# A change to a kernel

A Trainium2 kernel in Tile. Each change is traced through the code before it is run; then its result is given, and at the end why.

## The inputs

From the reference program:

~~~python
D_MODEL = 1024
BATCH = 1
SEQ = 512
DEPTH = 1
CHUNK = 64
N_HEADS_A = 4
HEAD_DIM_A = 64
WIDTH_A = N_HEADS_A * 2 * HEAD_DIM_A
Q_BLOCK = 128
N_HEADS_B = 8
HEAD_DIM_B = 64
WIDTH_B = N_HEADS_B * HEAD_DIM_B
N_PREV_CHUNKS = 8
REL_CLIP = 128
IN_COLS = 3 * WIDTH_A + 3 * WIDTH_B + 2 * D_MODEL
N_EXPERTS = 32
TOP_K = 4
D_FF = 1024
SWIGLU_ALPHA = 1.702
SWIGLU_LIMIT = 7.0
EXPERT_BLOCK = 128
DEEPNORM_ALPHA = (2 * DEPTH) ** 0.25
DEEPNORM_BETA = (8 * DEPTH) ** -0.25
LN_EPS = 1e-5
HEAD_DIM = D_MODEL // 16
NSA_HEADS = 6
NSA_KV_GROUPS = 2
NSA_HPG = NSA_HEADS // NSA_KV_GROUPS
CMP_BLOCK = 32
CMP_STRIDE = 16
CMP_HIDDEN = 2 * HEAD_DIM
SLC_BLOCK = 64
SLC_TOPN = 16
WINDOW = 512
NSA_QBLOCK = 64
FORCE_BONUS = 1000.0
NEG_BIG = -1e30
LB_FLOOR = 1e-30
SB_HEADS = 4
SB_QBLOCK = 128
HG_HEADS = 6
HG_KDIM = HEAD_DIM
HG_VDIM = HEAD_DIM
HG_CHUNK = 64
NUM_BUCKETS = 32
MAX_DISTANCE = 128
D_NSA = NSA_HEADS * HEAD_DIM
D_KV = NSA_KV_GROUPS * HEAD_DIM
D_SB = SB_HEADS * HEAD_DIM
def setup_inputs(seed=0):
    out = dict(first_inputs(seed))
    for name, value in second_inputs(seed + 1).items():
        if name != "x":
            out[name + "_2"] = value
    return out
def setup_inputs(seed=0):
    import zlib
    import numpy as np
    out = dict(_drawn_inputs(seed))
    spreads = {}
    factors = {'b_gate': 8.0,
     'lambda_q1': 24.477,
     'lambda_k1': 3.869,
     'lambda_q2': 4.906,
     'lambda_k2': 6.718,
     'subln_w': 5.452,
     'rel_bias': 8.0,
     'w_branch_b': 3.459,
     'b_router': 8.0,
     'b_exp_in': 8.0,
     'b_exp_out': 8.0,
     'cmp_pos_2': 8.0,
     'w_ck1_2': 5.547,
     'w_ck2_2': 5.529,
     'hg_norm_w_2': 5.943,
     'rel_bias_2': 5.089,
     'ln_b_2': 2.667}
    for name, (base, spread) in spreads.items():
        noise = np.random.default_rng([zlib.crc32(name.encode()), seed]).standard_normal(out[name].shape)
        drawn = base * np.exp(spread * noise) if base else spread * noise
        out[name] = jnp.asarray(drawn.astype(out[name].dtype))
    for name, factor in factors.items():
        out[name] = (out[name] * factor).astype(out[name].dtype)
    return out
~~~

## The kernel

This version passes the check below. Parts that the changes do not touch are left out, as marked.

~~~python
from contextlib import ExitStack
import numpy as np
import concourse.bacc as bacc
import concourse.bass as bass
import concourse.mybir as mybir
import concourse.tile as tile
from concourse._compat import with_exitstack
from concourse.bass_utils import run_bass_kernel_spmd
F32 = mybir.dt.float32
FR = mybir.dt.float32r
BF = mybir.dt.bfloat16
I32 = mybir.dt.int32
U32 = mybir.dt.uint32
AF = mybir.ActivationFunctionType
OP = mybir.AluOpType
AX = mybir.AxisListType
NEG = -1.0e30
ALPHA = 2.0 ** 0.25
NS, NH = 17, 10
LL = 6, 1
CE = 24
LP = 1
SM = 4
XO = "g0123"
MA, ME, MP, MV = 8, 14, 24, 34
HO, HI = 6, 3
W2 = 25
L2 = 1, 1
WC = 3
PV = (0,)
YS = ()
QT = "S"
MB = 0
SE = 12
PG = ()
FI = -1
RP = 1
HP = 50
F1, F2, F3 = "svpbqc", "h", "z"
WS, WN, WZ = 34, 78, 50
ZO = 3, 0, 1, 4, 2
FL, FS, FB = 9, 2, 0
AE = 29
RQ, LQ, S2 = 0, 0, 1
PO = (0, 1, 8, 12)
HK = (4, 5)
GE = 2
NL = "aAzZxyvw"
CH = "zZ"
P2 = 0
PB = 0
LE = 1
PS = (3,)
HF = 160
GX = 10
OL, OS, OL2, OS2, OE = 1, 1, 6, 0, 20
PK = [(k, i) for k in range(3) for i in range(4) if k < 2 or i]
GMAX = 7.0 * (1.0 + float(np.tanh(7.0 * 0.851)))
def f(ap):
    return ap.bitcast(F32)
def mix_in(main, fill, nm, nf):
    i = j = 0
    for _ in main:
        i += 1
        while j * nm < i * nf:
            j += 1
            if next(fill, 1):
                break
    for _ in fill:
        pass
def weave(*gs):
    gs = [[0.0, 1.0 / n, g] for g, n in gs]
    while gs:
        x = min(gs, key=lambda x: x[0])
        x[0] += x[1]
        if next(x[2], 1):
            gs.remove(x)
        else:
            yield
class K:
    def __init__(self, tc, ctx, a, out, dbg):
        self.tc, self.nc, self.a, self.out, self.dbg = tc, tc.nc, a, out, dbg
        E = ctx.enter_context
        self.const = E(tc.tile_pool(name="const", bufs=1))
        self.S = E(tc.tile_pool(name="S", bufs=NS))
        self.W = E(tc.tile_pool(name="W", bufs=2))
        self.P = E(tc.tile_pool(name="P", bufs=2, space=bass.MemoryType.PSUM))
        self.D = E(tc.tile_pool(name="D", bufs=1, space=bass.MemoryType.DRAM))
        self.n = self.nsc = 0
        self.ws_init()
    def uid(self, s):
        self.n += 1
        return f"{s}_{self.n}"
    def slot(self, shape, dt=FR, name="s", tag=None):
        small = tag == "H" if tag else int(np.prod(shape[1:])) <= 1024
        return self.S.tile(shape, dt, name=self.uid(name), tag="H" if small else "S", bufs=NH if small else NS)
    def ps(self, shape, tag, bufs):
        return self.P.tile(shape, F32, name=self.uid(tag), tag=tag, bufs=bufs)
    def mm(self, shape=(128, 512)):
        return self.ps(list(shape), "mm", 4)
    def tp(self, shape=(128, 4, 128)):
        return self.ps(list(shape), "tp", 2)
    def sc(self, shape=(128, 512)):
        return self.ps(list(shape), "sc", 2)
    def scm(self):
        self.nsc += 1
        return self.mm() if SM and self.nsc % SM == 0 else self.sc()
    def w(self, shape, dt, tag, bufs=2):
        return self.W.tile(shape, dt, name=self.uid(tag), tag=tag, bufs=bufs)
    def mm3(self, out, l, r, start, stop, **kw):
        (lh, ll), (rh, rl) = l, r
        mm = self.nc.tensor.matmul
        mm(out, lh, rh, start=start, stop=False, **kw)
        mm(out, lh, rl, start=False, stop=False, **kw)
        mm(out, ll, rh, start=False, stop=stop, **kw)
    def mm3s(self, ops, start, stop):
        for x, y in ((0, 0), (0, 1), (1, 0)):
            for out, l, r in ops:
                self.nc.tensor.matmul(out, l[x], r[y], start=start and x == y, stop=stop and x == 1)
    def split(self, src, hi, lo, scale=1.0, eng=None):
        nc = self.nc
        nc.scalar.activation(hi, src, AF.Copy, scale=scale)
        if scale == 1.0:
            (eng or nc.vector).tensor_tensor(lo, src, f(hi), op=OP.subtract)
        else:
            nc.vector.scalar_tensor_tensor(lo, src, scale, f(hi), op0=OP.mult, op1=OP.subtract)
    def ws_init(self):
        self.plan, self.raws, self.ready = [], [], []
        self.ws_ld = self.ws_sp = self.ws_used = 0
        self.look_l, self.look_s = 2, 1
        self.ws_cap = self.moe_at = 1 << 30
    def ws_add(self, shape, *pieces, joint=False, extra=False):
        self.plan.append((shape, pieces, joint, extra))
    def ws_cols(self, w, c0, n):
        w3 = w.rearrange("(k p) c -> p k c", p=128)[:, :, c0:c0 + n]
        self.ws_add([128, w3.shape[1], n], (lambda r: r, w3))
    def ws_pump(self, nl, ns):
# ... lines 138 to 146 left out
        while self.ws_sp < min(ns, self.ws_ld):
# ... lines 148 to 158 left out
            self.ws_sp += 1
    def ws_get(self):
        i = self.ws_used
        self.ws_used += 1
        self.ws_pump(i + 1 + self.look_s + self.look_l, i + 1 + self.look_s)
        r = self.ready[i]
        self.ready[i] = None
        return r
    def gb(self, g, b):
        t = self.slot([128, 2, 1024], F32, "gb")
        for i, n in enumerate((g, b)):
            ap = self.a[n]
            self.nc.sync.dma_start(t[:, i, :], bass.AP(tensor=ap.tensor, offset=ap.offset, ap=[[0, 128], [1, 1024]]))
        return t[:, 0, :], t[:, 1, :]
    def consts(self):
        nc, c = self.nc, self.const
        t = self.w([128, 512], I32, "s")
        nc.gpsimd.iota(t[:, :128], pattern=[[1, 128]], base=0, channel_multiplier=-1)
        self.ident = c.tile([128, 128], F32, name="ident")
        nc.vector.tensor_scalar(self.ident, t[:, :128], 0.0, None, op0=OP.is_equal)
        self.ones = c.tile([128, 128], F32, name="ones")
        nc.vector.memset(self.ones, 1.0)
        self.eps = c.tile([128, 1], F32, name="eps")
        nc.vector.memset(self.eps, 1e-5)
        self.mhalf = c.tile([128, 8], F32, name="mhalf")
        nc.vector.memset(self.mhalf, -0.5)
    def dists(self):
        nc = self.nc
        self.dist = self.slot([128, 512], F32, "dist")
        t2 = self.w([128, 512], I32, "s")
        nc.gpsimd.iota(t2, pattern=[[1, 512]], base=-384, channel_multiplier=-1)
        nc.scalar.activation(self.dist, t2, AF.Abs)
    def ln(self, x, g, b, out, kind, pool=1):
# ... lines 192 to 209 left out
        for i, sl in enumerate(sls):
            nc.scalar.activation(out[:, sl], x[:, sl], AF.Identity, scale=r[:, 1:2], bias=r[:, 2:3])
            nc.vector.tensor_tensor(out[:, sl], out[:, sl], g[:, sl], op=OP.mult)
            (nc.gpsimd if i < pool else nc.vector).tensor_tensor(out[:, sl], out[:, sl], b[:, sl], op=OP.add)
    def transp(self, src, i, hi, lo):
        nc = self.nc
        for g in range(2):
            tp = self.tp()
            for k in range(4):
                nc.tensor.transpose(tp[:, k, :], src[:, (4 * g + k) * 128:(4 * g + k + 1) * 128], self.ident)
            self.split(tp, hi[g][:, :, i * 128:(i + 1) * 128], lo[g][:, :, i * 128:(i + 1) * 128])
    def block1(self):
# ... lines 222 to 225 left out
        xT = [xs[i // 2][:, i % 2, :] for i in range(4)]
# ... lines 227 to 234 left out
        def gate_cols(n):
            jj, t, x = n // 4, n // 2 % 2, n % 2
            self.ws_cols(w_in, 3072 + t * 1024 + jj * 256 + 128 * x, 128)
# ... lines 238 to 262 left out
        hd = self.D.tile([512, 1024], F32, name="hd")
# ... lines 264 to 271 left out
        def proj_t(ps, w, c):
            for k in range(8):
                self.mm3(ps, (w[0][:, k, c:c + 128], w[1][:, k, c:c + 128]), rt(k), k == 0, k == 7)
                yield
# ... lines 276 to 297 left out
        def scores(qk, i, biases):
            kl = (i + 1) * 128
            sc = [self.sc() for _ in range(2)]
            q = slice(i * 128, i * 128 + 128)
            ps = [slice(0, 64), slice(64, 128)]
            self.mm3s([(sc[s][:, :kl], (qk[p, 0, 0, q], qk[p, 0, 1, q]), (qk[p, 1, 0, :kl], qk[p, 1, 1, :kl]))
                       for s, p in enumerate(ps)], True, True)
            return [self.softmax_exp(sc[s], kl, biases[s][:, 512 - kl:]) for s in range(2)]
# ... lines 306 to 314 left out
            def finish(i, p0):
                self.pT(p0, i, aT[:, i, :])
                yield
                self.pv(o, i, lambda kt: vt[:, kt, vc], aT[:, i, :])
# ... lines 319 to 357 left out
            def finish(i, ps):
                for s, p0 in enumerate(ps):
                    self.pT(p0, i, aTs[s][:, i, :])
                yield
                for s in range(2):
                    self.pv(o[64 * s:64 * s + 64], i, lambda kt: vt[:, kt, vc[s]], aTs[s][:, i, :])
                    yield
# ... lines 365 to 380 left out
        def gate(n):
            jj, t, x = n // 4, n // 2 % 2, n % 2
            if n % 4 == 0:
                gts[jj] = self.slot([128, 2, 2, 512], F32, "gt")
            ps = self.mm()
            yield from proj_t(ps, self.ws_get(), 0)
            j = 8 * t + 2 * jj + x
            nc.scalar.activation(gts[jj][:, t, x, :], ps, AF.Tanh, scale=0.5, bias=hbg[:, j:j + 1])
# ... lines 389 to 409 left out
        def fill(u):
            if u < 7:
                yield from unit_proj(u + 1)
            for n in range(u, GX if u == 7 else u + 1):
                yield from gate(n)
# ... lines 415 to 426 left out
        for _ in first:
# ... lines 428 to 432 left out
        sub = c.tile([128, 1], F32, name="sub")
        nc.scalar.dma_start(sub, a["subln_w"].rearrange("(p o) -> p o", o=1))
        bgate = c.tile([128, 16], F32, name="bgate")
        nc.scalar.dma_start(bgate, a["b_gate"])
        lamj = self.w([128, 512], F32, "s")[:, :64]
        lams = c.tile([128, 4], F32, name="lams")
# ... lines 439 to 442 left out
        nlam = c.tile([128, 1], F32, name="nlam")
        nc.vector.scalar_tensor_tensor(nlam, lams[:, 1:2], -0.2, lams[:, 0:1], op0=OP.add, op1=OP.subtract)
        nc.vector.tensor_scalar(sub, sub, 0.8, None, op0=OP.mult)
        hbg = c.tile([128, 16], F32, name="hbg")
        nc.vector.tensor_scalar(hbg, bgate, 0.5, None, op0=OP.mult)
        for u in range(8):
            if u == 2:
                rbd = self.D.tile([128, 8, 384], F32, name="rbd")
                nrb0 = c.tile([128, 8], F32, name="nrb0")
# ... lines 452 to 487 left out
        h1d = self.D.tile([512, 1024], F32, name="h1d")
        self.h1d = h1d
        def sink(i, h1):
            if not S2:
                yield
            tk = slice(128 * i, 128 * i + 128)
            nc.scalar.dma_start(h1d[tk, :], h1)
            if self.dbg == "h1":
                nc.sync.dma_start(self.out[tk, :], h1)
            self.route_t(i, h1)
            if S2:
                yield
            self.route(i)
        hs = [self.slot([128, 1024], F32, "hr") for _ in range(4)]
        self.out_proj(mTh, mTl, hd, hs, "ln1_g", "ln1_b", sink, "aA")
    def moe_plan(self):
        a = self.a
        self.moe_at = len(self.plan)
        def w_in(e):
            for k in range(8):
                n = 1024 if e == 0 and k in HK else 2048
                for c in range(0, 2048, n):
                    self.ws_add([128, n], (lambda r: r, a["w_exp_in"][e, k * 128:(k + 1) * 128, c:c + n]),
                                extra=n == 1024)
        def w_out(e):
            for k in range(4):
                self.ws_add([128, 2, 1024], (lambda r: r, a["w_exp_out"][e, k * 256:(k + 1) * 256, :]
                                             .rearrange("(k p) c -> p k c", p=128)))
        for e in range(31):
            w_in(e)
            if e:
                w_out(e - 1)
        w_out(30)
        w_in(31)
        w_out(31)
    def moe_consts(self):
# ... lines 524 to 526 left out
        self.br = c.tile([128, 32], F32, name="br")
        ap = a["b_router"]
        nc.scalar.dma_start(self.br, bass.AP(tensor=ap.tensor, offset=ap.offset, ap=[[0, 128], [1, 32]]))
        it = self.w([128, 512], I32, "s")
        nc.gpsimd.iota(it[:, :128], pattern=[[1, 128]], base=1, channel_multiplier=0)
        self.iota1 = c.tile([128, 128], F32, name="iota1")
        nc.vector.tensor_copy(self.iota1, it[:, :128])
        self.iota32 = c.tile([128, 32], F32, name="iota32")
        nc.vector.tensor_scalar(self.iota32, self.iota1[:, :32], -1.0, None, op0=OP.add)
        it = self.w([128, 512], I32, "s")
        nc.gpsimd.iota(it[:, :128], pattern=[[1, 128]], base=0, channel_multiplier=-1)
        self.tri = c.tile([128, 128], BF, name="tri")
        nc.vector.tensor_scalar(self.tri, it[:, :128], 0.0, None, op0=OP.is_gt)
        self.onesb = c.tile([128, 128], BF, name="onesb")
        nc.vector.memset(self.onesb, 1.0)
        self.pidx = c.tile([128, 1], F32, name="pidx")
        nc.vector.tensor_scalar(self.pidx, it[:, 0:1], -1.0, None, op0=OP.mult)
        self.pbig = c.tile([128, 1], F32, name="pbig")
        nc.vector.tensor_scalar(self.pbig, self.pidx, 4096.0, None, op0=OP.add)
        self.pidx1 = c.tile([128, 1], F32, name="pidx1")
        nc.vector.tensor_scalar(self.pidx1, self.pidx, 1.0, None, op0=OP.add)
        e64 = c.tile([64, 32], FR, name="e64")
        for i in range(2):
            sl = slice(32 * i, 32 * i + 32)
            nc.vector.tensor_copy(e64[sl, :], self.ident[sl, sl])
        self.e64 = e64
        self.selb = c.tile([128, 4, 32], BF, name="selb")
        self.posm = c.tile([128, 4, 32], F32, name="posm")
        self.V = c.tile([128, 4, 32, 6], BF, name="V")
        for i in range(4):
            nc.vector.memset(self.V[:, i, :, 1], 128.0 * i - 4096.0)
        self.gate_in, self.hx = {}, {}
        self.G = c.tile([128, 4, 32], F32, name="G")
        self.ybuf = self.D.tile([2048, 1024], F32, name="ybuf")
        self.identb = c.tile([128, 128], BF, name="identb")
        nc.vector.tensor_copy(self.identb, self.ident)
    def oh4(self, ixf):
        oh = self.w([128, 4, 32], F32, "oh4", 1)
        self.nc.vector.tensor_tensor(oh, self.iota32[:, None, :].to_broadcast([128, 4, 32]),
                                     ixf[:, :, None].to_broadcast([128, 4, 32]), op=OP.is_equal)
        return oh
    def route_t(self, i, h1):
        nc = self.nc
        hx = self.hx[i] = self.slot([128, 8, 128], F32, "hx")
        for g in range(2):
            tp = self.tp()
            for k in range(4):
                nc.tensor.transpose(tp[:, k, :], h1[:, (4 * g + k) * 128:(4 * g + k + 1) * 128], self.ident)
            nc.scalar.copy(hx[:, 4 * g:4 * g + 4, :], tp)
    def route(self, i):
        nc, hx = self.nc, self.hx.pop(i)
        ps = self.sc()
        for k in range(8):
            nc.tensor.matmul(ps[:, :32], hx[:, k, :], self.wr[:, k, :], start=k == 0, stop=k == 7)
# ... lines 581 to 584 left out
        ix = self.w([128, 8], U32, "ix")
# ... lines 586 to 588 left out
        oh = self.oh4(ixf)
# ... lines 590 to 601 left out
    def gates_of(self, i):
        nc = self.nc
        mx, ixf = self.gate_in.pop(i)
        nm = self.w([128, 1], F32, "nm")
        nc.vector.tensor_scalar(nm, mx[:, 0:1], -1.0, None, op0=OP.mult)
        g4 = self.w([128, 4], F32, "g4")
        sm = self.w([128, 1], F32, "gsm")
        nc.scalar.activation(g4, mx[:, 0:4], AF.Exp, bias=nm, accum_out=sm)
        nc.vector.reciprocal(sm, sm)
        nc.vector.tensor_scalar(g4, g4, sm, None, op0=OP.mult)
        oh = self.oh4(ixf)
        nc.vector.tensor_tensor(oh, oh, g4[:, :, None].to_broadcast([128, 4, 32]), op=OP.mult)
        nc.vector.tensor_reduce(out=self.G[:, i, :], in_=oh.rearrange("p j e -> p e j"), axis=AX.X, op=OP.add)
        self.split3(self.G[:, i, :], self.V[:, i, :, 3:6])
    def split3(self, src, dst):
        nc = self.nc
        r = self.w([128, 32], F32, "sp3")[:, :src.shape[1]]
        nc.vector.tensor_copy(dst[:, :, 0], src)
        nc.vector.tensor_tensor(r, src, dst[:, :, 0], op=OP.subtract)
        nc.vector.tensor_copy(dst[:, :, 1], r)
        nc.vector.tensor_tensor(dst[:, :, 2], r, dst[:, :, 1], op=OP.subtract)
    def moe_bias(self):
        nc, a = self.nc, self.a
        self.bin = self.slot([64, 2048], FR, "bin")
        for c in range(2):
            sl = slice(1024 * c, 1024 * c + 1024)
            raw = self.slot([64, 1024], F32, "braw")
            for i in range(2):
                nc.gpsimd.dma_start(raw[32 * i:32 * i + 32, :], a["b_exp_in"][:, sl])
            nc.scalar.activation(self.bin[:, sl], raw, AF.Copy)
            nc.vector.tensor_tensor(raw[32:64, :], raw[32:64, :], f(self.bin[32:64, sl]), op=OP.subtract)
            nc.scalar.activation(self.bin[32:64, sl], raw[32:64, :], AF.Copy)
    def moe_xg(self):
        xg = self.slot([128, 2, 1024], F32, "xg")
        self.xg = [xg[:, i, :] for i in range(2)]
        for x in self.xg:
            self.nc.gpsimd.memset(x, 0.0)
    def plane_zero(self):
        nc = self.nc
        z = self.slot([128, 1024], F32, "z0")
        nc.gpsimd.memset(z, 0.0)
        for i in range(4):
            nc.scalar.dma_start(self.ybuf[1536 + 128 * i:1664 + 128 * i, :], z)
    def acc_load(self):
        nc = self.nc
        self.acc = [self.slot([128, 2, 1024], F32, "acc") for _ in range(2)]
        bout = self.slot([32, 1024], F32, "bout")
        nc.gpsimd.dma_start(bout, self.a["b_exp_out"])
        for i in range(4):
            nc.gpsimd.dma_start(self.acc[i // 2][:, i % 2, :], self.h1d[128 * i:128 * i + 128, :])
        return bout
    def acc_bias(self, bout):
        nc = self.nc
        for i in range(4):
            tp = self.tp()
            nc.tensor.transpose(tp[:32, 0, :], self.G[:, i, :], self.ident)
            gT = self.w([32, 128], F32, "gT", 1)
            nc.scalar.copy(gT, tp[:32, 0, :])
            for n in range(2):
                pb = self.sc()
                nsl = slice(512 * n, 512 * n + 512)
                nc.tensor.matmul(pb, gT, bout[:, nsl], start=True, stop=True)
                av = self.acc[i // 2][:, i % 2, nsl]
                nc.vector.scalar_tensor_tensor(av, av, ALPHA, pb, op0=OP.mult, op1=OP.add)
    def onehot(self, e):
        oh = self.w([128, 4, 128], BF, "oh", 1)
        self.nc.vector.tensor_tensor(oh, self.iota1[:, None, :].to_broadcast([128, 4, 128]),
                                     self.posm[:, :, e:e + 1].to_broadcast([128, 4, 128]), op=OP.is_equal)
        return oh
    def moe_index(self, e, gates=True):
        oh, V = self.onehot(e), [self.V[:, i, e, :] for i in range(4)]
        return self.slots_of(oh, V), self.gates_at(oh, V) if gates else None
    def slots_of(self, oh, V):
        nc = self.nc
        ps = self.tp()
        for i in range(4):
            nc.tensor.matmul(ps[:, 0, :3], oh[:, i, :], V[i][:, 0:3], start=i == 0, stop=i == 3)
        ixf = self.w([128, 2], F32, "sxf")
        nc.vector.tensor_reduce(out=ixf[:, 1:2], in_=ps[:, 0, 0:3], axis=AX.X, op=OP.add)
        nc.vector.tensor_reduce(out=ixf[:, 0:1], in_=ps[:, 0, 0:2], axis=AX.X, op=OP.add)
        ix = self.w([128, 2], I32, "sx", 6)
        nc.vector.tensor_scalar(ix, ixf, self.pbig, None, op0=OP.add)
        return ix.bitcast(U32)
    def gates_at(self, oh, V):
        nc = self.nc
        ps = self.tp()
        for i in range(4):
            nc.tensor.matmul(ps[:, 0, :3], oh[:, i, :], V[i][:, 3:6], start=i == 0, stop=i == 3)
        g = self.w([128, 1], F32, "sg", 4)
        nc.vector.tensor_reduce(out=g, in_=ps[:, 0, 0:3], axis=AX.X, op=OP.add)
        return g
    def moe_gather(self, e, ix):
        nc = self.nc
        xg = self.xg[e % 2]
        nc.gpsimd.indirect_dma_start(out=xg, out_offset=None, in_=self.h1d[:, :],
                                     in_offset=bass.IndirectOffsetOnAxis(ap=ix[:, 0:1], axis=0),
                                     bounds_check=511, oob_is_err=False)
        return xg
    def t128(self, src, scale=1.0):
        nc = self.nc
        xT = [self.slot([128, 8, 128], FR, "xT") for _ in range(2)]
        for g in range(2):
            tp = self.tp()
            for k in range(4):
                nc.tensor.transpose(tp[:, k, :], src[g][:, k * 128:(k + 1) * 128], self.ident)
            ks = slice(4 * g, 4 * g + 4)
            self.split(tp, xT[0][:, ks, :], xT[1][:, ks, :], scale)
        return xT
    def moe_h(self, xT, ones, brow, get, hb=None):
        nc = self.nc
        hb = hb or [self.mm() for _ in range(4)]
        for n in range(4):
            nc.tensor.matmul(hb[n], ones, brow[:, n * 512:(n + 1) * 512], start=True, stop=False)
        k = n = 0
        while k < 8:
            wh, wl = get()
            for c in range(0, wh.shape[1], 512):
                self.mm3(hb[n], (xT[0][:, k, :], xT[1][:, k, :]), (wh[:, c:c + 512], wl[:, c:c + 512]), False, k == 7)
                k, n = k + n // 3, (n + 1) % 4
        return hb
    def swiglu(self, hb):
        nc = self.nc
        r = []
        for n in range(2):
            t = self.w([128, 512], F32, "s", 2)
            nc.scalar.activation(t, hb[n], AF.Tanh, scale=0.851)
            u = self.w([128, 512], F32, "p", 4)
            nc.scalar.activation(u, hb[2 + n], AF.Identity, bias=1.0)
            nc.vector.scalar_tensor_tensor(t, t, 1.0, hb[n], op0=OP.add, op1=OP.mult)
            nc.vector.tensor_scalar(u, u, 8.0, -6.0, op0=OP.min, op1=OP.max)
            nc.vector.scalar_tensor_tensor(u, t, GMAX, u, op0=OP.min, op1=OP.mult)
            r.append(u)
        return r
    def moe_y(self, aT, get, bank=None):
        yb = [(bank or self.sc)() for _ in range(2)]
        k = n = 0
        while k < 8:
            wh, wl = get()
            if len(wh.shape) == 3:
                wh, wl = (x.rearrange("p k c -> p (k c)") for x in (wh, wl))
            for c in range(0, wh.shape[1], 512):
                self.mm3(yb[n], (aT[0][:, k, :], aT[1][:, k, :]), (wh[:, c:c + 512], wl[:, c:c + 512]), k == 0, k == 7)
                k, n = k + n, 1 - n
        return yb
    def y_out(self, yb, ix, g):
        nc = self.nc
        y = self.slot([128, 1024], F32, "h4")
        for n in range(2):
            nc.scalar.activation(y[:, n * 512:n * 512 + 512], yb[n], AF.Copy, scale=g)
        self.moe_scatter(y, ix)
    def moe_scatter(self, y, ix):
        self.nc.gpsimd.indirect_dma_start(out=self.ybuf[:, :], out_offset=bass.IndirectOffsetOnAxis(ap=ix[:, 1:2], axis=0),
                                          in_=y, in_offset=None, bounds_check=2047, oob_is_err=False)
    def plane(self, k):
        r = []
        for i in range(4):
            n = 2 if k in PS else 1
            if i % n == 0:
                yp = self.slot([128, n, 1024], F32, "yp")
                r0 = k * 512 + i * 128
                (self.nc.sync if k in YS else self.nc.gpsimd).dma_start(yp, self.ybuf[r0:r0 + 128 * n, :].rearrange("(i p) c -> p i c", p=128))
            r.append(yp[:, i % n, :])
        return k, r
    def combine(self, k, yp, tiles=range(4)):
        for i in tiles:
            av = self.acc[i // 2][:, i % 2, :]
            (self.nc.gpsimd if (k, i) in PK else self.nc.vector).tensor_tensor(av, av, yp[i], op=OP.add)
    def count(self):
# ... lines 770 to 773 left out
        self.xb = xb = c.tile([128, 32], F32, name="xb")
# ... lines 775 to 777 left out
        self.nx = c.tile([128, 2], F32, name="nx")
        nc.vector.tensor_reduce(out=self.nx[:, 0:1], in_=xb, axis=AX.X, op=OP.add)
        nxi = c.tile([128, 2], I32, name="nxi")
        nc.vector.tensor_copy(nxi[:, 0:1], self.nx[:, 0:1])
        self.nxi = nxi
    def overflow(self, free):
        nc, a = self.nc, self.a
        n = nc.values_load(self.nxi[0:1, 0:1], min_val=0, max_val=16)
        with self.tc.If(n > 0):
            with self.tc.For_i(0, n, 1) as j:
                t = self.slot([128, 256], F32, "ovf")
                jf, ef, bf, ecol = (t[:, x:x + 1] for x in range(4))
                cum, le, oe = t[:, 32:64], t[:, 64:96], t[:, 96:128]
                nc.vector.tensor_copy(jf, self.iota32[:, bass.ds(j, 1)])
                nc.vector.tensor_tensor_scan(cum, self.xb, self.iota32[:, 0:1].to_broadcast([128, 32]), 0.0, op0=OP.add, op1=OP.add)
                nc.vector.tensor_scalar(le, cum, jf, None, op0=OP.is_le)
                nc.vector.tensor_reduce(out=ef, in_=le, axis=AX.X, op=OP.add)
                nc.vector.tensor_tensor(le, le, self.xb, op=OP.mult)
                nc.vector.tensor_reduce(out=bf, in_=le, axis=AX.X, op=OP.add)
                nc.vector.tensor_tensor(bf, jf, bf, op=OP.subtract)
                nc.vector.tensor_scalar(bf, bf, 1.0, 128.0, op0=OP.add, op1=OP.mult)
                ei = self.w([128, 1], I32, "ovi", 1)
                nc.vector.tensor_copy(ei, ef)
                er = nc.sync.value_load(ei[0:1, 0:1], min_val=0, max_val=31)
                nc.vector.tensor_scalar(oe, self.iota32, ef, None, op0=OP.is_equal)
                pr = t[:, 128:256].rearrange("p (i e) -> p i e", i=4)
                pos = t[:, 4:8]
                oeb = oe[:, None, :].to_broadcast([128, 4, 32])
                nc.vector.tensor_tensor(pr, self.posm, oeb, op=OP.mult)
                nc.vector.tensor_reduce(out=pos, in_=pr, axis=AX.X, op=OP.add)
                nc.vector.tensor_scalar(pos, pos, bf, None, op0=OP.subtract)
                oh = self.w([128, 4, 128], BF, "oh", 1)
                nc.vector.tensor_tensor(oh, self.iota1[:, None, :].to_broadcast([128, 4, 128]),
                                        pos[:, :, None].to_broadcast([128, 4, 128]), op=OP.is_equal)
                V = self.w([128, 4, 6], BF, "ovV", 1)
                nc.vector.tensor_copy(V, self.V[:, :, 0, :])
                nc.vector.tensor_scalar(V[:, :, 0], pos, -1.0, self.pidx1, op0=OP.mult, op1=OP.add)
                nc.vector.tensor_tensor(pr, self.V[:, :, :, 2], oeb, op=OP.mult)
                nc.vector.tensor_reduce(out=t[:, 8:12], in_=pr, axis=AX.X, op=OP.add)
                nc.vector.tensor_copy(V[:, :, 2], t[:, 8:12])
                nc.vector.tensor_tensor(pr, self.G, oeb, op=OP.mult)
                nc.vector.tensor_reduce(out=t[:, 12:16], in_=pr, axis=AX.X, op=OP.add)
                self.split3(t[:, 12:16], V[:, :, 3:6])
                ix = self.slots_of(oh, [V[:, i, :] for i in range(4)])
                g = self.gates_at(oh, [V[:, i, :] for i in range(4)])
                x = self.moe_gather(free, ix)
                xT = self.t128([x[:, :512], x[:, 512:]])
                nc.vector.tensor_scalar(ecol, self.pidx, 32.0, -32.0, op0=OP.is_ge, op1=OP.mult)
                nc.vector.tensor_tensor(ecol, ecol, self.pidx, op=OP.add)
                e64 = self.w([64, 2], FR, "ove", 1)
                nc.vector.tensor_scalar(e64[:, 0:1], ecol[:64, :], ef[:64, :], None, op0=OP.is_equal)
                w1 = a["w_exp_in"][bass.ds(er, 1)].rearrange("o (k p) c -> p (o k) c", p=128)
                w2 = a["w_exp_out"][bass.ds(er, 1)].rearrange("o (k p) c -> p (o k) c", p=128)
                it = iter([w[:, k, c:c + 512] for w in (w1, w2) for k in range(8) for c in range(0, w.shape[2], 512)])
                def get():
                    raw, hi, lo = self.w([128, 512], F32, "bias", 3), self.w([128, 512], FR, "p", 4), self.w([128, 512], FR, "p", 4)
                    nc.sync.dma_start(raw, next(it))
                    self.split(raw, hi, lo)
                    return hi, lo
                hb = self.moe_h(xT, e64[:, 0:1].to_broadcast([64, 128]), self.bin, get)
                aT = self.t128(self.swiglu(hb), 0.5)
                self.y_out(self.moe_y(aT, get), ix, g)
    def moe(self):
        nc = self.nc
        self.look_l, self.look_s = LL
        self.ws_cap = self.moe_end
# ... lines 844 to 848 left out
        self.moe_xg()
        ix, xg, xT, gs = {}, {}, {}, {}
        for e in range(2):
            with self.tc.high_priority(RQ if e == 0 else 0):
                ix[e], _ = self.moe_index(e, False)
                xg[e] = self.moe_gather(e, ix[e])
            if FB == e:
                self.tc.no_sync_barrier()
        x0 = xg.pop(0)
        xT[0] = self.t128([x0[:, :512], x0[:, 512:]])
        aT = None
        def y(e):
            self.y_out(self.moe_y(aT, self.ws_get, self.mm if e == 0 else None), ix.pop(e), gs.pop(e))
        def gates():
            for i in range(4):
                self.gates_of(i)
            for x in range(3):
                gs[x] = self.gates_at(self.onehot(x), [self.V[:, i, x, :] for i in range(4)])
        def next_x(e):
            x = xg.pop(e)
            xT[e] = self.t128([x[:, :512], x[:, 512:]])
        for e in range(32):
            if e == OE:
                self.overflow(e % 2)
            if e == 0 and GE == 0:
                gates()
            if e + 2 < 32:
                ix[e + 2], gs[e + 2] = self.moe_index(e + 2, e > 0)
                xg[e + 2] = self.moe_gather(e + 2, ix[e + 2])
            if e == CE:
                b2 = self.block2_load()
# ... lines 880 to 886 left out
            if e == 31:
                self.look_s = LE
                oh = self.onehot(31)
                tp = self.tp()
                for i in range(4):
                    nc.tensor.matmul(tp[:, i, :], oh[:, i, :], self.identb, start=True, stop=True)
                ohT = self.slot([128, 512], FR, "ohT")
                nc.scalar.copy(ohT, tp.rearrange("p i t -> p (i t)"))
                pl = [self.plane(1)]
                y(30)
                late = [self.plane(k) for k in (2, 3)[:P2]]
            hb = self.moe_h(xT.pop(e), self.e64[:, e:e + 1].to_broadcast([64, 128]), self.bin, self.ws_get,
                            [x() for x in (self.sc, self.mm) * 2] if e == 1 else None)
            if e == AE + 1:
                self.acc_bias(bout)
            for x in pl:
                self.combine(*x)
            if e == 0:
                next_x(1)
                if GE == 1:
                    gates()
            r = self.swiglu(hb)
            if e == 0 and GE == 2:
                gates()
            if 0 < e < 31:
                y(e - 1)
            aT = self.t128(r, 0.5)
            if e == 31:
                pl = late + [self.plane(k) for k in (2, 3)[P2:]]
            if 0 < e < 31:
                next_x(e + 1)
        self.ws_cap = self.moe_end + WC
        if PB & 1:
            self.combine(*pl[0])
        if PB & 2:
            self.combine(*pl[1], (0,))
        if PB & 4:
            self.combine(*pl[1], (1,))
        yb = self.moe_y(aT, self.ws_get)
        self.tc.no_sync_barrier()
        if not PB & 1:
            self.combine(*pl[0])
        yt = self.slot([128, 2, 1024], FR, "yt")
        for n in range(2):
            nsl = slice(512 * n, 512 * n + 512)
            self.split(yb[n], yt[:, 0, nsl], yt[:, 1, nsl])
        def last(i):
            if i > 1 or not PB & 2 << i:
                self.combine(*pl[1], (i,))
            for n in range(2):
                nsl = slice(512 * n, 512 * n + 512)
                ps = self.mm()
                for x in range(2):
                    nc.tensor.matmul(ps, ohT[:, 128 * i:128 * i + 128], yt[:, x, nsl], start=x == 0, stop=x == 1)
                av = self.acc[i // 2][:, i % 2, nsl]
                nc.vector.scalar_tensor_tensor(av, ps, self.G[:, i, 31:32], av, op0=OP.mult, op1=OP.add)
        self.moe_last = last
    def softmax_exp(self, sc, kl, bias):
        nc = self.nc
        s = self.w([128, 512], F32, "s", 2)
        mn = self.w([128, 1], F32, "mn", 4)
        nc.vector.tensor_tensor_reduce(s[:, :kl], sc[:, :kl], bias, op0=OP.add, op1=OP.min, scale=1.0, scalar=3e38,
                                       accum_out=mn)
        p = self.w([128, 512], F32, "p", 4)
        sm = self.w([128, 1], F32, "sm", 6)
        nc.scalar.activation(p[:, :kl], s[:, :kl], AF.Exp, scale=-1.0, bias=mn, accum_out=sm)
        return p, sm
    def pT(self, p, i, aT):
        tp = self.tp()
        for kt in range(i + 1):
            self.nc.tensor.transpose(tp[:, kt, :], p[:, kt * 128:(kt + 1) * 128], self.ident)
        kl = 128 * i + 128
        self.nc.scalar.copy(aT[:, :kl], tp.rearrange("p k t -> p (k t)")[:, :kl])
    def pv(self, o, i, v, aT, start=True, stop=True):
        for kt in range(i + 1):
            self.nc.tensor.matmul(o[:, i * 128:(i + 1) * 128], v(kt), aT[:, kt * 128:(kt + 1) * 128],
                                  start=start and kt == 0, stop=stop and kt == i)
    def block2_plan(self):
        w, a = self.a["w_in_2"], self.a
        c0 = 0
# ... lines 967 to 976 left out
    def block2_load(self):
        nc, c, a = self.nc, self.const, self.a
        cs = self.slot([128, 512], F32, "cst")
        nc.gpsimd.dma_start(cs, a["cst"][:, 0:512])
        lb = c.tile([128, 6, 3], F32, name="lb")
        nc.gpsimd.dma_start(lb[:, 0, :], a["hg_lb_2"])
        self.hnw = c.tile([128, 3], F32, name="hnw")
        nc.gpsimd.dma_start(self.hnw, a["hg_norm_w_2"])
        return cs, lb
    def block2_consts(self, cs, lb):
        nc, c, a = self.nc, self.const, self.a
        self.tmask = c.tile([128, 6, 64], mybir.dt.uint8, name="tmask")
        nc.vector.tensor_copy(self.tmask.rearrange("p a b -> p (a b)"), cs[:, :384])
        self.triI = c.tile([128, 128], F32, name="triI")
# ... lines 991 to 1001 left out
    def block2_bias(self):
# ... lines 1003 to 1008 left out
        self.t5d = self.D.tile([128, 6, 384], F32, name="t5d")
        self.t5f = c.tile([128, 6], F32, name="t5f")
# ... lines 1011 to 1023 left out
        for i, (n0, n1, c0) in enumerate(((0, 7, 159), (0, 15, 31), (7, 23, 15), (15, 31, 15))):
# ... lines 1025 to 1028 left out
    def block2(self):
        nc, a = self.nc, self.a
        TT, TS, STT, ACT = nc.vector.tensor_tensor, nc.vector.tensor_scalar, nc.vector.scalar_tensor_tensor, nc.scalar.activation
# ... lines 1032 to 1037 left out
        x2d = self.D.tile([512, 1024], F32, name="x2d")
# ... lines 1039 to 1043 left out
        T = {}
        def hv_proj(i, w):
            ps = self.mm()
            for x in range(2):
                for k in range(8):
                    self.mm3(ps[:, 256 * x:256 * x + 256], rtt(k, i), (w[x][0][:, k, :], w[x][1][:, k, :]), k == 0, k == 7)
            nc.scalar.copy(T["hv"][:, i, :], ps)
# ... lines 1051 to 1066 left out
        def proj_t(n=128):
            w = self.ws_get()
            ps = self.mm()
            for k in range(8):
                self.mm3(ps[:n], (w[0][:, k, :], w[1][:, k, :]), rt(k), k == 0, k == 7)
                yield
            self.pj = ps
        def P_fq(j):
            T["hj", j] = self.slot([128, 4, 512], F32, "hj")
            yield from proj_t()
            nc.vector.tensor_copy(T["hj", j][:, 0, :], self.pj)
            yield from proj_t()
            nc.scalar.copy(T["hj", j][:, 1, :], self.pj)
# ... lines 1080 to 1119 left out
        def P_blocks():
# ... lines 1121 to 1123 left out
            for t in range(2):
                yield from proj_t()
                Yr = self.slot([128, 16, 2, 32], F32, "Yr")
                Y = self.slot([128, 16, 2, 64], FR, "Y")
# ... lines 1128 to 1185 left out
        def P_nq():
            nq = self.slot([128, 2, 2, 512], FR, "nq")
            T["nq"] = [nq[:, 0], nq[:, 1], self.slot([128, 2, 512], FR, "nq")]
            for j in range(3):
                yield from proj_t()
                self.split(self.pj, T["nq"][j][:, 0, :], T["nq"][j][:, 1, :], scale=-0.125)
        def silu(dst):
            t = self.w([128, 512], F32, "s", 2)
            ACT(t, self.pj, AF.Tanh, scale=0.5)
            STT(dst, t, 1.0, self.pj, op0=OP.add, op1=OP.mult)
        mT = {}
        def mslot(j):
            q = j // 4
            if q not in mT:
                mT[q] = self.slot([128, 4, 512], FR, "mTh"), self.slot([128, 4, 512], FR, "mTl")
            return mT[q][0][:, j % 4, :], mT[q][1][:, j % 4, :]
        def P_zh():
            for j in range(3):
                yield from proj_t()
                z = self.slot([128, 512], F32, "z")
                silu(z)
                tp = self.tp()
                for c in range(4):
                    nc.tensor.transpose(tp[:, c, :], T["ho"][:, j, 128 * c:128 * c + 128], self.ident)
                t = self.w([128, 512], F32, "p", 4)
                STT(t, tp.rearrange("p c t -> p (c t)"), self.hnw[:, j:j + 1], z, op0=OP.mult, op1=OP.mult)
                self.split(t, *mslot(5 + j), scale=0.5)
        def P_z():
            z4, z1 = self.slot([128, 4, 512], F32, "z4"), self.slot([128, 512], F32, "z1")
            z = [z4[:, x, :] for x in range(4)] + [z1]
            for x, j in enumerate(ZO):
                yield from proj_t()
                silu(z[x])
                T["z", j] = z[x]
        def mix(j, o):
            while ("z", j) not in T:
                yield
            t = self.w([128, 512], F32, "p", 4)
            TT(t, T["z", j], o, op=OP.mult)
            self.split(t, *mslot(j), scale=0.5)
        lb = self.lb
        hps = slice(0, 64), slice(64, 128)
        def hgrn_in(j):
# ... lines 1229 to 1238 left out
            B = f_
# ... lines 1240 to 1263 left out
        def hgrn_tree(j):
            S4, B, q, key, att = T["hg", j]
            for lv in range(6):
                half = 2 << lv
                L = S4[:, 2 + lv % 2, :]
# ... lines 1269 to 1271 left out
                R = Bv[:, :, 0, half - 1:half].to_broadcast([128, 4 * nb, half])
# ... lines 1273 to 1276 left out
                Q = T["Q"][:, lv % 2]
# ... lines 1278 to 1290 left out
        def hgrn_out(j):
            S4, B, q, key, att = T.pop(("hg", j))
            QK = self.slot([128, 2, 512], F32, "hw")
# ... lines 1294 to 1300 left out
            D = self.w([128, 4], F32, "hD")
# ... lines 1302 to 1309 left out
            S = self.w([128, 128], F32, "hS", 2)
# ... lines 1311 to 1313 left out
            for c in range(4):
                cs = slice(128 * c, 128 * c + 128)
                if c < 3:
                    U = self.sc()
# ... lines 1318 to 1340 left out
        def hgrn():
            T["ho"] = self.slot([128, 3, 512], F32, "ho")
            T["Q"] = self.slot([128, 2, 2, 256], F32, "hq", QT)
            nc.gpsimd.memset(T["Q"], 0.0)
            for j in range(5):
                yield from weave(*[(g(x), n) for g, x, n in ((hgrn_out, j - 2, HO), (hgrn_tree, j - 1, 12), (hgrn_in, j, HI))
                                   if 0 <= x < 3])
        def stick():
            c0 = (0, 0, 384, 640)
            def pair():
                return self.slot([128, 2, 512], F32, "sa"), self.slot([128, 2, 768], F32, "sb")
            def at(p, kt, x=slice(None)):
                return p[kt > 0][:, x, c0[kt]:c0[kt] + 512 - 128 * kt]
            for j in range(2):
# ... lines 1355 to 1445 left out
                def finish(i, br, ps):
                    aT = self.slot([128, 2, 512], F32, "aT")
                    for s, p0 in enumerate(ps):
                        self.pT(p0, i, aT[:, s, :])
                    yield
                    for s in range(2):
                        hp = slice(64 * s, 64 * s + 64)
                        self.pv(o[hp], i, lambda kt: T["v"][:, br, kt, hp], aT[:, s, :], False, br == 1 and i == 3)
                        yield
# ... lines 1455 to 1478 left out
        def chain(*gs):
            for x in gs:
                yield from x
        for _ in P_fq(0):
            pass
        def bias():
            self.block2_bias()
            yield
        def some(g, n):
            for _ in range(n):
                if next(g, 1):
                    break
                yield
# ... lines 1492 to 1495 left out
        for _ in weave((chain(*[parts[x]() for x in F2]), W2), (some(st, SE), max(SE, 1))):
            pass
        for _ in weave((st, WS), (ns, WN), (chain(*[parts[x]() for x in F3]), WZ)):
# ... lines 1499 to 1505 left out
        def sink(i, y):
            q = 512 if i == 3 else 1024
            for c in range(0, 1024, q):
                (nc.scalar if c else nc.sync).dma_start(self.out[128 * i:128 * i + 128, c:c + q], y[:, c:c + q])
            yield
# ... lines 1511 to 1550 left out
def tile_kernel(ctx: ExitStack, tc: tile.TileContext, a, out, dbg=None):
    k = K(tc, ctx, a, out, dbg)
    k.block1()
    if dbg not in ("attn", "merged", "h1"):
        k.moe()
        k.block2()
def lay_out(i):
# ... lines 1558 to 1567 left out
    r["b_gate"] = np.ascontiguousarray(r["b_gate"][0].reshape(16, 128).T)
    def pair(c0):
        return [c0 + 64 * h + d for h in (0, 3, 1, 4, 2, 5) for d in range(64)]
    def span(c0, n):
        return list(range(c0, c0 + n))
    fq = [c for j in range(3) for c0 in (2962, 2578) for c in span(c0 + 128 * j, 128)]
# ... lines 1574 to 1601 left out
def build(arrs, out_shape=(512, 1024), dbg=None):
    nc = bacc.Bacc("TRN2", target_bir_lowering=False, num_devices=1)
    aps = {}
    for n, v in arrs.items():
        aps[n] = nc.dram_tensor(f"in_{n}_dram", v.shape, mybir.dt.from_np(v.dtype), kind="ExternalInput").ap()
    o = nc.dram_tensor("out_0_dram", out_shape, F32, kind="ExternalOutput").ap()
    with tile.TileContext(nc) as tc:
        tile_kernel(tc, aps, o, dbg)
    return nc
def kernel(**inputs):
    arrs = lay_out(inputs)
    nc = build(arrs)
    r = run_bass_kernel_spmd(nc, [{f"in_{n}_dram": v for n, v in arrs.items()}], core_ids=[0])
    return r.results[0]["out_0_dram"].reshape(1, 512, 1024)
~~~

## The check

Each version is built for the chip and then run in the instruction-level simulator with its race detector on. The run must end, and the outputs must be finite and agree with the reference within bounds. A version can fail by a data race, a semaphore race, a deadlock, NaN or inf, wrong values, a read of memory that it has not written, or a refusal by the build. The simulator fills memory that was never written with NaN and refuses most reads of bytes that still belong to an earlier tile. Tile gives a tile its slot at its first write; tiles of one tag take their slots in the order in which the code first writes them, while other ready work may be reordered; a deadlock over slots is found when the kernel is built. The race detector takes semaphore waits and drains, with what follows from them, as order. Queue order serves between TensorE's matmuls and transposes, except in the row-tile case below; on another engine it does not order a compute instruction's write after an earlier compute instruction's read, whatever the distance. It also counts as data races, when nothing orders them, two engines on one PSUM bank and 32-partition quadrant, reads included; two matmuls from different row tiles of one tiling mode into one bank and quadrant; and two Pool instructions in which different Q7 cores both read or both write the same 16 partitions, the cores being counted from each operand's start partition. A wait on an engine's compute instruction covers its earlier compute instructions. Most reads of SBUF or PSUM bytes last written under another tensor's name are refused, padding included.

## Change 1, to the kernel above

~~~diff
--- before.py
+++ after.py
@@ -112,7 +112,7 @@
         mm = self.nc.tensor.matmul
         mm(out, lh, rh, start=start, stop=False, **kw)
         mm(out, lh, rl, start=False, stop=False, **kw)
-        mm(out, ll, rh, start=False, stop=stop, **kw)
+        return mm(out, ll, rh, start=False, stop=stop, **kw)
     def mm3s(self, ops, start, stop):
         for x, y in ((0, 0), (0, 1), (1, 0)):
             for out, l, r in ops:
@@ -512,7 +512,7 @@
         def w_out(e):
             for k in range(4):
                 self.ws_add([128, 2, 1024], (lambda r: r, a["w_exp_out"][e, k * 256:(k + 1) * 256, :]
-                                             .rearrange("(k p) c -> p k c", p=128)))
+                                             .rearrange("(p k) c -> p k c", k=2)))
         for e in range(31):
             w_in(e)
             if e:
@@ -545,7 +545,8 @@
         nc.vector.tensor_scalar(self.pbig, self.pidx, 4096.0, None, op0=OP.add)
         self.pidx1 = c.tile([128, 1], F32, name="pidx1")
         nc.vector.tensor_scalar(self.pidx1, self.pidx, 1.0, None, op0=OP.add)
-        e64 = c.tile([64, 32], FR, name="e64")
+        e64 = c.tile([128, 32], FR, name="e64")
+        nc.gpsimd.memset(f(e64), 0.0)
         for i in range(2):
             sl = slice(32 * i, 32 * i + 32)
             nc.vector.tensor_copy(e64[sl, :], self.ident[sl, sl])
@@ -555,6 +556,9 @@
         self.V = c.tile([128, 4, 32, 6], BF, name="V")
         for i in range(4):
             nc.vector.memset(self.V[:, i, :, 1], 128.0 * i - 4096.0)
+        self.m6 = c.tile([128, 6], F32, name="m6")
+        nc.vector.memset(self.m6, 1.0)
+        nc.vector.memset(self.m6[:, 3:4], 0.0)
         self.gate_in, self.hx = {}, {}
         self.G = c.tile([128, 4, 32], F32, name="G")
         self.ybuf = self.D.tile([2048, 1024], F32, name="ybuf")
@@ -622,13 +626,14 @@
         nc.vector.tensor_tensor(dst[:, :, 2], r, dst[:, :, 1], op=OP.subtract)
     def moe_bias(self):
         nc, a = self.nc, self.a
-        self.bin = self.slot([64, 2048], FR, "bin")
+        self.bin = self.slot([128, 2048], FR, "bin")
+        nc.gpsimd.memset(f(self.bin[64:128, :]), 0.0)
         for c in range(2):
             sl = slice(1024 * c, 1024 * c + 1024)
             raw = self.slot([64, 1024], F32, "braw")
             for i in range(2):
                 nc.gpsimd.dma_start(raw[32 * i:32 * i + 32, :], a["b_exp_in"][:, sl])
-            nc.scalar.activation(self.bin[:, sl], raw, AF.Copy)
+            nc.scalar.activation(self.bin[:64, sl], raw, AF.Copy)
             nc.vector.tensor_tensor(raw[32:64, :], raw[32:64, :], f(self.bin[32:64, sl]), op=OP.subtract)
             nc.scalar.activation(self.bin[32:64, sl], raw[32:64, :], AF.Copy)
     def moe_xg(self):
@@ -670,7 +675,17 @@
         return oh
     def moe_index(self, e, gates=True):
         oh, V = self.onehot(e), [self.V[:, i, e, :] for i in range(4)]
-        return self.slots_of(oh, V), self.gates_at(oh, V) if gates else None
+        if not gates:
+            return self.slots_of(oh, V), None
+        nc = self.nc
+        ps = self.tp()
+        for i in range(4):
+            nc.tensor.matmul(ps[:, 0, :6], oh[:, i, :], V[i], start=i == 0, stop=i == 3)
+        sc = self.w([128, 6], F32, "sxg", 4)
+        nc.vector.tensor_tensor_scan(sc, self.m6, ps[:, 0, :6], 0.0, op0=OP.mult, op1=OP.add)
+        ix = self.w([128, 2], I32, "sx", 6)
+        nc.vector.tensor_scalar(ix, sc[:, 1:3], self.pbig, None, op0=OP.add)
+        return ix.bitcast(U32), sc[:, 5:6]
     def slots_of(self, oh, V):
         nc = self.nc
         ps = self.tp()
@@ -698,16 +713,22 @@
                                      bounds_check=511, oob_is_err=False)
         return xg
     def t128(self, src, scale=1.0):
-        nc = self.nc
         xT = [self.slot([128, 8, 128], FR, "xT") for _ in range(2)]
+        for _ in self.t128_in(xT, src, scale):
+            pass
+        return xT
+    def t128_in(self, xT, src, scale=1.0, pairs=False):
+        nc = self.nc
         for g in range(2):
             tp = self.tp()
             for k in range(4):
-                nc.tensor.transpose(tp[:, k, :], src[g][:, k * 128:(k + 1) * 128], self.ident)
+                c0 = k // 2 * 256 + k % 2
+                nc.tensor.transpose(tp[:, k, :], src[g][:, c0:c0 + 255:2] if pairs else src[g][:, k * 128:(k + 1) * 128],
+                                    self.ident)
             ks = slice(4 * g, 4 * g + 4)
             self.split(tp, xT[0][:, ks, :], xT[1][:, ks, :], scale)
-        return xT
-    def moe_h(self, xT, ones, brow, get, hb=None):
+            yield
+    def moe_h(self, xT, ones, brow, get, hb=None, beside=None):
         nc = self.nc
         hb = hb or [self.mm() for _ in range(4)]
         for n in range(4):
@@ -716,8 +737,13 @@
         while k < 8:
             wh, wl = get()
             for c in range(0, wh.shape[1], 512):
-                self.mm3(hb[n], (xT[0][:, k, :], xT[1][:, k, :]), (wh[:, c:c + 512], wl[:, c:c + 512]), False, k == 7)
+                at = self.mm3(hb[n], (xT[0][:, k, :], xT[1][:, k, :]), (wh[:, c:c + 512], wl[:, c:c + 512]), False, k == 7)
                 k, n = k + n // 3, (n + 1) % 4
+                if beside and n == 0 and k < 8:
+                    with self.tc.issue_after(at.ins):
+                        next(beside, 0)
+        for _ in beside or ():
+            pass
         return hb
     def swiglu(self, hb):
         nc = self.nc
@@ -834,7 +860,7 @@
                     nc.sync.dma_start(raw, next(it))
                     self.split(raw, hi, lo)
                     return hi, lo
-                hb = self.moe_h(xT, e64[:, 0:1].to_broadcast([64, 128]), self.bin, get)
+                hb = self.moe_h(xT, e64[:, 0:1].to_broadcast([64, 128]), self.bin[:64, :], get)
                 aT = self.t128(self.swiglu(hb), 0.5)
                 self.y_out(self.moe_y(aT, get), ix, g)
     def moe(self):
@@ -856,7 +882,7 @@
                 self.tc.no_sync_barrier()
         x0 = xg.pop(0)
         xT[0] = self.t128([x0[:, :512], x0[:, 512:]])
-        aT = None
+        aT = r = None
         def y(e):
             self.y_out(self.moe_y(aT, self.ws_get, self.mm if e == 0 else None), ix.pop(e), gs.pop(e))
         def gates():
@@ -864,9 +890,17 @@
                 self.gates_of(i)
             for x in range(3):
                 gs[x] = self.gates_at(self.onehot(x), [self.V[:, i, x, :] for i in range(4)])
-        def next_x(e):
-            x = xg.pop(e)
-            xT[e] = self.t128([x[:, :512], x[:, 512:]])
+        def beside(e):
+            nonlocal aT
+            if e == 0:
+                yield
+            elif r is not None:
+                aT = [self.slot([128, 8, 128], FR, "xT") for _ in range(2)]
+                yield from self.t128_in(aT, r, 0.5, True)
+            if e < 31:
+                x = xg.pop(e + 1)
+                xT[e + 1] = [self.slot([128, 8, 128], FR, "xT") for _ in range(2)]
+                yield from self.t128_in(xT[e + 1], [x[:, :512], x[:, 512:]])
         for e in range(32):
             if e == OE:
                 self.overflow(e % 2)
@@ -895,26 +929,26 @@
                 pl = [self.plane(1)]
                 y(30)
                 late = [self.plane(k) for k in (2, 3)[:P2]]
-            hb = self.moe_h(xT.pop(e), self.e64[:, e:e + 1].to_broadcast([64, 128]), self.bin, self.ws_get,
-                            [x() for x in (self.sc, self.mm) * 2] if e == 1 else None)
+            hb = self.moe_h(xT.pop(e), self.e64[:, e:e + 1].to_broadcast([128, 128]), self.bin, self.ws_get,
+                            [x() for x in (self.sc, self.mm) * 2] if e == 1 else None, beside(e))
             if e == AE + 1:
                 self.acc_bias(bout)
             for x in pl:
                 self.combine(*x)
-            if e == 0:
-                next_x(1)
-                if GE == 1:
-                    gates()
+            if e == 0 and GE == 1:
+                gates()
             r = self.swiglu(hb)
             if e == 0 and GE == 2:
                 gates()
             if 0 < e < 31:
                 y(e - 1)
-            aT = self.t128(r, 0.5)
+            if e in (OE - 1, 30, 31):
+                aT = [self.slot([128, 8, 128], FR, "xT") for _ in range(2)]
+                for _ in self.t128_in(aT, r, 0.5, True):
+                    pass
+                r = None
             if e == 31:
                 pl = late + [self.plane(k) for k in (2, 3)[P2:]]
-            if 0 < e < 31:
-                next_x(e + 1)
         self.ws_cap = self.moe_end + WC
         if PB & 1:
             self.combine(*pl[0])
~~~

### Trace

1. The diff, hunk by hunk.
- `mm3` returns its last matmul.
- `w_out` loads row `256k + 2p + kk` into partition p, plane kk; the tile is still [128,2,1024].
- `e64` grows to [128,32], with a Pool memset before the two VectorE copies.
- `m6` is a new const [128,6].
- `self.bin` grows to [128,2048], tag S; Pool zeroes rows 64..127 and the ScalarE copy covers `[:64]`.
- `moe_index` uses one 6-column matmul group in a tp bank, a scan, and new tag `sxg` (4 bufs).
- `t128` becomes a wrapper on the generator `t128_in`, with optional stride-2 columns.
- `moe_h` advances `beside` under `issue_after`.
- Overflow passes `self.bin[:64, :]`.
- In `moe`, `next_x` becomes `beside`, and aT is made one `moe_h` later.

2. Does the contraction order of the second matmul still agree? In `t128_in` with pairs, `c0 = k // 2 * 256 + k % 2`. For k=0 the slice is 0:255:2, columns 0..254, 128 of them. For k=1 it is 1:256:2, columns 1..255. For k=3 it is 257:512:2, columns 257..511, 128 of them and inside 512. So `xT[:, 4g+k]` at partition p holds column `512g + 256(k//2) + 2p + k%2`. In `moe_y` a weight tile is flattened to `p (k c)`, and counter k rises after two 512-pieces, so k = 2·tile + kk with row `256·tile + 2p + kk`. For k=5 both sides give 512 + 2p + 1. The orders match.

3. Do all users of aT use the matching order? `beside` passes True, and so does the eager branch for e = 19, 30 and 31. Overflow reads `w2` by `(k p) c` and calls `self.t128(self.swiglu(hb), 0.5)`, whose pairs is False. The input side keeps `(k p)` rows in `w_in` and plain columns for x. Each pair is consistent.

4. First trips of the loop. At e=0, r is None; `beside(0)` yields once, then transposes `xg.pop(1)` at k=2 and k=3. With `HK = (4, 5)` the 1024-wide pieces take n through 0,1 and 2,3, so the n==0 test still fires once per k. Then r = swiglu(0). At e=1, `beside(1)` makes aT from r(0) and then xT[2]; swiglu(1) rebinds r only after the generator is drained by `for _ in beside or ()`; y(0) reads aT(0). The gates of 0..2 were set by `gates()` at e=0. The weight order (w_in(1), w_out(0)) is unchanged.

5. Middle trip. At e=19, `beside(19)` makes aT(18) and xT[20]; y(18) consumes aT(18); then the eager branch makes aT(19) and sets r=None. At e=20 overflow gathers into `xg[0]`. That buffer held expert 20's rows, already read in `moe_h(19)`, and gather(22) follows. y(19) uses the eager aT. At e=21 `beside` takes r(20). No expert is dropped or doubled.

6. Last trips. At e=30 `beside` makes aT(29) and xT[31]; y(29) runs; the eager branch makes aT(30). At e=31, y(30) comes before `moe_h`; `beside(31)` finds r None and e not below 31, so it ends at once. The eager aT(31) feeds the final `moe_y`. Closed.

7. Scan values. The state is m6·state + ps, with m6 = 1,1,1,0,1,1. Results: p0, p0+p1, p0+p1+p2, p3, p3+p4, p3+p4+p5. `sc[:, 1:3]` gives the gather sum and then the scatter sum, the same columns as `ixf[:, 0:1]` and `ixf[:, 1:2]`. Column 5 is the gate. An empty slot gives 0 + pbig, at least 4096, beyond both bounds. The scan has one tensor input in PSUM and one in SBUF, which the Trainium skill's page on PSUM allows. The output is fp32 in SBUF.

8. Are all six V columns written? The joint path runs only for `e > 0`; `gates_of` fills 3:6 at e=0. The earlier calls pass gates False and use 0:3.

9. Does `sxg` with 4 bufs suffice? At trip e a tile for e+2 is made while e-1, e and e+1 are live: four. y(e-1) releases one before the next trip. `sx` has 6 bufs and four live, five with overflow.

10. Tag p has 4 bufs. r(e-1) holds two until the transposes inside `moe_h(e)`; swiglu(e) takes two more after. Overflow needs p tiles, and r is None there, which is what the 19 case serves. Other p users in the hidden part of `moe` cannot be counted, but two slots remain for them.

11. H slots: an xT tile is 1024 elements, so tag H, 10 slots. In `moe_h(e)`: xT(e) 2, aT(e-1) 2, xT(e+1) 2, six in all, plus h4. At e=30, if bout and a four-tile plane were also live, the sum would be 11. Could that close a cycle through tp? xT(31)'s splits would hold both tp banks while `acc_bias` waits for one. But xT(30) is released at the last matmul of `moe_h(30)`, which needs neither tp nor H once the transposes are issued; two slots return and xT(31) gets its second. The left-out lines around acc_load hold the true count; the printed ones show no cycle.

12. Does `issue_after` form a cycle? The transposes follow a matmul already traced; they need r(e-1) or a gather from earlier trips, and tp, whose earlier holders precede them. hb in mm does not wait for aT. At e=1 hb takes two sc and two mm, and y(0) takes the other two mm. No backward edge appears.

13. Zero rows. The bias matmul now has K=128: `e64` rows 64..127 are zero by the full memset, with the copies to rows 0..63 ordered after it by Tile. `bin` rows 64..127 are zeroed under the same tile name and rows 0..63 come from ScalarE. No NaN enters and the sum is unchanged. The memsets write through `f(...)`, a float32 view of float32r bytes; zero is the same in both. Whether the builder wants a float32r writer, the Trainium skill does not say.

14. Pool cores. `memset(f(self.bin[64:128, :]))` starts at partition 64, so core 0 covers 64..79, where a full-height Pool memset such as `moe_xg` uses core 4. The check names such pairs as races when no wait lies between. The bytes are disjoint, so a data dependence supplies no wait between them. The call place of `moe_bias` is in the left-out lines, and DMA issues with slot waits sit between. This stays open as a possible race, not shown by printed lines.

15. Do the stride-2 transposes and strided scalars stay legal? Partitions come from dim 0 with step one, and the later step of 2 is an element step. `sc[:, 5:6]` is a [128,1] pointer. The operands of the VectorE instructions that the change adds start at partition 0, so these mix no quadrants. The two `m6` memsets overlap and Tile tracks them.

16. Weighing. The index algebra, rotation and scan agree at every trip. The riskiest new access is the `bin[64:128]` memset, for its Pool cores, followed by the float32r zero writes. For the values the deciding line is `c0 = k // 2 * 256 + k % 2` against `(p k) c -> p k c`, and they agree. The forecast is a pass, with the residual on a data race.

Verdict before the run: it passes the check (chance of passing: 72 in 100).

### Result

The version passed the check. It also gave the right result on a Trainium2 chip.

## Why change 1 passed

A near version deadlocked:

~~~text
DeadlockException: Deadlock detected!
Tile p_2062_10104 (needed by I-10003, BassTileConditionalBlock from kernel.py::811) is waiting for a slot of tag 'p' of pool 'W' (bufs=4); only 2 of that tag's slots are held (by p_2024_9897, p_2026_9904), but this control-flow block can't start until as many are free as its body uses.
[cut]
~~~

From that version to this one:

~~~diff
--- before.py
+++ after.py
@@ -113,5 +113,5 @@
         mm(out, lh, rh, start=start, stop=False, **kw)
         mm(out, lh, rl, start=False, stop=False, **kw)
-        mm(out, ll, rh, start=False, stop=stop, **kw)
+        return mm(out, ll, rh, start=False, stop=stop, **kw)
     def mm3s(self, ops, start, stop):
         for x, y in ((0, 0), (0, 1), (1, 0)):
@@ -738,8 +738,9 @@
             wh, wl = get()
             for c in range(0, wh.shape[1], 512):
-                self.mm3(hb[n], (xT[0][:, k, :], xT[1][:, k, :]), (wh[:, c:c + 512], wl[:, c:c + 512]), False, k == 7)
+                at = self.mm3(hb[n], (xT[0][:, k, :], xT[1][:, k, :]), (wh[:, c:c + 512], wl[:, c:c + 512]), False, k == 7)
                 k, n = k + n // 3, (n + 1) % 4
                 if beside and n == 0 and k < 8:
-                    next(beside, 0)
+                    with self.tc.issue_after(at.ins):
+                        next(beside, 0)
         for _ in beside or ():
             pass
@@ -942,5 +943,5 @@
             if 0 < e < 31:
                 y(e - 1)
-            if e in (30, 31):
+            if e in (OE - 1, 30, 31):
                 aT = [self.slot([128, 8, 128], FR, "xT") for _ in range(2)]
                 for _ in self.t128_in(aT, r, 0.5, True):
~~~

The change postpones the transposes of r(e-1) into `moe_h(e)`, so `swiglu(e-1)`'s two `u` tiles, tag `p` with 4 bufs, stay held past the end of the trip. At e = 20 `self.overflow(e % 2)` runs before `moe_h(20)`. Its conditional block uses four `p` slots: `swiglu` asks for two at 4 bufs, and each `get` takes `hi` and `lo`.

The near version, with `if e in (30, 31)`, kept r(19) across that block. Its message says two `p` slots were held and that the block "can't start until as many are free as its body uses". The holders' release needs the transposes in `beside(20)`, which the code puts after the block. The two named tiles are likely r(19); the message does not say so. That is a circle.

`if e in (OE - 1, 30, 31)` transposes r(19) at trip 19 and sets `r = None`, so the block can find all four slots free. In the kernel before the change, `aT = self.t128(r, 0.5)` in every trip did the same.

The deciding rule, that a control-flow block starts only when as many slots are free as its body uses, comes from the message. The `issue_after` lines also differ, but the message does not touch them; either edit alone was not run. The near version gave no program for a chip.

The trace in hindsight. Step 10 decided it: "r is None there, which is what the 19 case serves". It did not state the rule that the whole block's slots must be free at once.

Step 9 is false in "four live, five with overflow": `overflow` stands before `moe_index(e + 2, ...)`, so at e = 20 three `ix` tiles (19, 20, 21) are live, and overflow's makes four of six.

Step 14 guessed that "DMA issues with slot waits sit between"; the place of `moe_bias` is left out. The simulator reported no such race in this version, which proves nothing for the chip. Step 11 leaned on hidden lines around `acc_load`; the build found no slot cycle there. Step 13's doubt about float32r memsets is settled: the build took them.

To carry over. When a change keeps tiles live across a Tile `If` or loop block, count the slots of each tag the block's body uses against those still held at its start, and, where the two together exceed that tag's bufs, check that enough of the holders' last reads are coded before the block.
